# A change to a kernel

A Trainium2 kernel in Tile. Each change is traced through the code before it is run; then its result is given, and at the end why.

## The inputs

From the reference program:

~~~python
D_MODEL = 1024
BATCH = 1
SEQ = 1024
DEPTH = 2
MLA_HEADS = 6
MLA_Q_RANK = 384
MLA_KV_RANK = 256
MLA_NOPE = 64
MLA_ROPE = 32
MLA_QK = MLA_NOPE + MLA_ROPE
MLA_V = 64
DIFF_HEADS = 4
DIFF_QK = 64
DIFF_V = 2 * DIFF_QK
GQA_HEADS = 6
GQA_KV_HEADS = 2
GQA_GROUP = GQA_HEADS // GQA_KV_HEADS
GQA_DIM = 64
GRID_W = 64
Q_BLOCK = 128
ROPE_THETA = 10000.0
EPS = 1e-6
FFN_HIDDEN = -(-(8 * D_MODEL) // (3 * 256)) * 256
IN_SIZES = [
    MLA_Q_RANK, MLA_KV_RANK, MLA_ROPE,
    DIFF_HEADS * 2 * DIFF_QK, DIFF_HEADS * 2 * DIFF_QK, DIFF_HEADS * DIFF_V,
    GQA_HEADS * GQA_DIM, GQA_KV_HEADS * GQA_DIM, GQA_KV_HEADS * GQA_DIM,
]
IN_WIDTH = sum(IN_SIZES)
IN_OFFSETS = [int(v) for v in np.cumsum(IN_SIZES)[:-1]]
MIX_WIDTH = MLA_HEADS * MLA_V + DIFF_HEADS * DIFF_V + GQA_HEADS * GQA_DIM
kernel_name = "hybrid_mla_diff_axialgqa_encoder"
_drawn_inputs = setup_inputs
def setup_inputs(seed: int = 0) -> dict:
    key = jax.random.key(seed)
    ks = jax.random.split(key, 24)
    L = DEPTH
    return {
        "x": jax.random.normal(ks[0], (BATCH, SEQ, D_MODEL), jnp.float32),
        "attn_norm": _gain(ks[1], (L, D_MODEL)),
        "w_in": _normal(ks[2], (L, D_MODEL, IN_WIDTH), D_MODEL ** -0.5),
        "mla_q_norm": _gain(ks[3], (L, MLA_Q_RANK)),
        "mla_w_uq": _normal(ks[4], (L, MLA_Q_RANK, MLA_HEADS * MLA_QK), MLA_Q_RANK ** -0.5),
        "mla_kv_norm": _gain(ks[5], (L, MLA_KV_RANK)),
        "mla_w_ukv": _normal(ks[6], (L, MLA_KV_RANK, MLA_HEADS * (MLA_NOPE + MLA_V)), MLA_KV_RANK ** -0.5),
        "mla_q_gain": _gain(ks[7], (L, MLA_QK)),
        "mla_k_gain": _gain(ks[8], (L, MLA_QK)),
        "diff_q_gain": _gain(ks[9], (L, DIFF_QK)),
        "diff_k_gain": _gain(ks[10], (L, DIFF_QK)),
        "diff_lq1": _normal(ks[11], (L, DIFF_QK), 0.1),
        "diff_lk1": _normal(ks[12], (L, DIFF_QK), 0.1),
        "diff_lq2": _normal(ks[13], (L, DIFF_QK), 0.1),
        "diff_lk2": _normal(ks[14], (L, DIFF_QK), 0.1),
        "diff_out_gain": _gain(ks[15], (L, DIFF_V)),
        "gqa_q_gain": _gain(ks[16], (L, GQA_DIM)),
        "gqa_k_gain": _gain(ks[17], (L, GQA_DIM)),
        "w_o": _normal(ks[18], (L, MIX_WIDTH, D_MODEL), MIX_WIDTH ** -0.5),
        "ffn_norm": _gain(ks[19], (L, D_MODEL)),
        "w_gate_up": _normal(ks[20], (L, D_MODEL, 2 * FFN_HIDDEN), D_MODEL ** -0.5),
        "w_down": _normal(ks[21], (L, FFN_HIDDEN, D_MODEL), FFN_HIDDEN ** -0.5),
    }
def setup_inputs(seed=0):
    import zlib
    import numpy as np
    out = dict(_drawn_inputs(seed))
    spreads = {}
    factors = {'mla_q_norm': 8.0,
     'mla_kv_norm': 8.0,
     'mla_q_gain': 8.0,
     'mla_k_gain': 8.0,
     'diff_q_gain': 4.562,
     'diff_k_gain': 4.201,
     'diff_lq1': 3.384,
     'diff_out_gain': 4.359,
     'gqa_q_gain': 8.0,
     'gqa_k_gain': 8.0,
     'ffn_norm': 3.144}
    for name, (base, spread) in spreads.items():
        noise = np.random.default_rng([zlib.crc32(name.encode()), seed]).standard_normal(out[name].shape)
        drawn = base * np.exp(spread * noise) if base else spread * noise
        out[name] = __import__('jax').numpy.asarray(drawn.astype(out[name].dtype))
    for name, factor in factors.items():
        out[name] = (out[name] * factor).astype(out[name].dtype)
    return out
~~~

## The kernel

This version passes the check below. Parts that the changes do not touch are left out, as marked.

~~~python
import math
from contextlib import ExitStack
from itertools import zip_longest
import numpy as np
import concourse.bass as bass
import concourse.tile as tile
from concourse import mybir
from concourse._compat import with_exitstack
from concourse.masks import make_identity
F32 = mybir.dt.float32
F32R = mybir.dt.float32r
I32 = mybir.dt.int32
# ... lines 13 to 15 left out
PSUM = bass.MemoryType.PSUM
P = 128
D = 1024
S = 1024
TT = S // P
KT = D // P
L = 2
EPS = 1e-6
HM, QR, KVR, NOPE, ROPE, VM = 6, 384, 256, 64, 32, 64
# ... lines 25 to 29 left out
MIX = HM * VM + HD * 2 * DD + HG * DG
KO = MIX // P
# ... lines 32 to 34 left out
def tables():
# ... lines 36 to 38 left out
        )
        a = pos.astype(np.float32)[:, None] * inv.astype(np.float32)[None, :]
        return np.cos(a).astype(np.float32), np.sin(a).astype(np.float32)
    pos = np.arange(S)
    cm, sm = cs(pos, ROPE)
    cd, sd = cs(pos, DD)
    cr, sr = cs(pos // 64, DG // 2)
    cc, sc = cs(pos % 64, DG // 2)
    t = [cm, cm, -sm, sm], [cd, cd], [-sd, sd], [cr, cr, cc, cc], [-sr, sr, -sc, sc]
    t = [t[0][:2], t[0][2:], *t[1:]]
    t = [np.concatenate(x, axis=1).reshape(TT, P, -1).transpose(1, 0, 2).reshape(P, -1) for x in t]
    return np.ascontiguousarray(np.concatenate(t, axis=1))
T_MLA, T_DIFF, T_GQA = 0, 2 * TT * ROPE, 2 * TT * (ROPE + DD)
@with_exitstack
def encoder(ctx: ExitStack, tc: tile.TileContext, a: dict, out: bass.AP):
    nc = tc.nc
    ve, ac, po, pe, sy = nc.vector, nc.scalar, nc.gpsimd, nc.tensor, nc.sync
    const = ctx.enter_context(tc.tile_pool(name="const", bufs=1))
    lay = ctx.enter_context(tc.tile_pool(name="lay", bufs=2))
    banks = {}
    def psum(t, o):
        if banks:
            banks["pool"].release()
        banks["pool"] = tc.alloc_tile_pool(name="psp", bufs=2, space=PSUM, reuse_waits="tile")
        banks["t"], banks["o"] = t, o
    dram = ctx.enter_context(tc.tile_pool(name="dram", bufs=2, space=bass.MemoryType.DRAM))
    def ps_s(name):
        return banks["pool"].tile([P, 2, 512], F32, tag="s", name=name)
    def ps_t(name):
        return banks["pool"].tile([P, 512], F32, tag="t", name=name, bufs=banks["t"])
    def ps_o(name, n=512):
# ... lines 70 to 78 stand in the diff
    po.memset(ones, 1.0)
    epsd = const.tile([P, 1], F32, name="epsd")
    po.memset(epsd, EPS)
    def f(t):
        return t.bitcast(F32)
    def place(pool, *tags):
        for tag, n, dt, bufs in tags:
            pool.tile([P, n], dt, tag=tag, name=tag, bufs=bufs)
    def split(h, lo, src, hi_eng=None, lo_eng=None):
        (hi_eng or ac.copy)(h, src)
        (lo_eng or ve).tensor_tensor(out=lo, in0=src, in1=f(h), op=ALU.subtract)
    def newton(pool, v, n, tag):
        i = pool.tile([P, n], I32, tag=tag + "i", name="i")
        h = pool.tile([P, n], F32, tag=tag + "h", name="h")
        t = pool.tile([P, n], F32, tag=tag + "t", name="t")
        r = pool.tile([P, n], F32, tag=tag + "r", name="r")
        ve.tensor_scalar(i, v.bitcast(I32), 1, None, ALU.arith_shift_right)
        ve.tensor_scalar(r.bitcast(I32), i, -1, 0x5F3759DF, ALU.mult, ALU.add)
        ve.tensor_scalar(h, v, -0.5, None, ALU.mult)
        for _ in range(3):
            ve.tensor_tensor(out=t, in0=r, in1=r, op=ALU.mult)
            ve.tensor_tensor(out=t, in0=t, in1=h, op=ALU.mult)
            ve.scalar_tensor_tensor(out=r, in0=t, scalar=1.5, in1=r, op0=ALU.add, op1=ALU.mult)
        return r
    def rsq(pool, ssq, n, inv, scale, tag):
        v = pool.tile([P, n], F32, tag=tag + "v", name="v")
        ve.tensor_scalar(v, ssq, inv, EPS, ALU.mult, ALU.add)
        r = newton(pool, v, n, tag)
        if scale != 1.0:
            ve.tensor_scalar(r, r, float(scale), None, ALU.mult)
        return r
    def gain_cols(src, n, name):
        t = lay.tile([P, n], F32, tag=name, name=name)
        sy.dma_start(out=t, in_=src.rearrange("(k p) -> p k", p=P))
        return t
    def mm3(ps, xh, xl, wh, wl, first, last, more=False):
        pe.matmul(ps, xl, wh, start=first, stop=False, skip_group_check=more)
        pe.matmul(ps, xh, wl, start=False, stop=False, skip_group_check=more)
        pe.matmul(ps, xh, wh, start=False, stop=last, skip_group_check=more)
    def layer_gains(l):
        lam_init = 0.8 - 0.6 * math.exp(-0.3 * l)
        g_ffn = gain_cols(a["ffn_norm"][l], KT, "g_ffn")
# ... lines 121 to 123 left out
        sy.dma_start(out=g_do, in_=a["diff_out_gain"][l].unsqueeze(1))
        ve.tensor_scalar_mul(g_do, g_do, 1.0 - lam_init)
        return g_ffn, g_cq, g_ckv, g_do
    def neg_lambda(l):
        lam_init = 0.8 - 0.6 * math.exp(-0.3 * l)
        lq = lay.tile([64, 4], F32, tag="lq", name="lq")
        for i, n in enumerate(("diff_lq1", "diff_lq2", "diff_lk1", "diff_lk2")):
            sy.dma_start(out=lq[:, i : i + 1], in_=a[n][l].unsqueeze(1))
# ... lines 132 to 136 left out
        ac.activation(le, pl_[:, 0:2], AF.Exp)
        nlam = lay.tile([P, 1], F32, tag="nlam", name="nlam")
        ve.tensor_tensor(out=nlam, in0=le[:, 1:2], in1=le[:, 0:1], op=ALU.subtract)
# ... lines 140 to 142 left out
    xpool = tc.alloc_tile_pool(name="x0", bufs=1, side="right", reuse_waits="tile")
    X = xpool.tile([P, TT, D], F32, name="X")
    xin = a["x"][0]
    for l in range(L):
        here, there = ("right", "left") if l % 2 == 0 else ("left", "right")
        qm = dram.tile([2, HM, QK, S], F32, tag="qm", name="qm")
        km = dram.tile([2, HM, QK, S], F32, tag="km", name="km")
        vm = dram.tile([HM, P, TT * 2 * VM], F32, tag="vm", name="vm")
        qd = dram.tile([2, 2 * HD, DD, S], F32, tag="qd", name="qd")
        kd = dram.tile([2, 2 * HD, DD, S], F32, tag="kd", name="kd")
        vd = dram.tile([HD, P, TT * 4 * DD], F32, tag="vd", name="vd")
        qg = dram.tile([2, HG, DG, S], F32, tag="qg", name="qg")
        kg = dram.tile([2, KVG, DG, S], F32, tag="kg", name="kg")
        vg = dram.tile([KVG, P, TT * 2 * DG], F32, tag="vg", name="vg")
        cqd = dram.tile([2, QR, S], F32, tag="cqd", name="cqd")
        ckd = dram.tile([2, KVR, S], F32, tag="ckd", name="ckd")
        od = dram.tile([TT, MIX, 2 * P], F32, tag="od", name="od")
        xnp = tc.alloc_tile_pool(name=f"xn{l}", bufs=1, side=there, reuse_waits="tile")
        bp = tc.alloc_tile_pool(name=f"b{l}", bufs=2, side=there, reuse_waits="tile")
# ... lines 162 to 164 left out
        def weights(src, nk, n, meanwhile=None):
            hs, ls = [], []
            for k0 in range(0, nk, 2):
# ... lines 168 to 170 left out
                raw = bp.tile([P, kn, n], F32, tag="wraw", name="wraw", bufs=2, padded_shape=[P, 2, 384])
                sy.dma_start(out=raw, in_=src[:, k0 : k0 + kn, :])
                h = bp.tile([P, kn, n], F32R, tag="wh", name="wh", bufs=6, padded_shape=[P, 2, 384])
                lo = bp.tile([P, kn, n], F32R, tag="wl", name="wl", bufs=6, padded_shape=[P, 2, 384])
                split(h, lo, raw, lo_eng=ve if meanwhile and k0 % 4 else po)
                hs += [h[:, i, :] for i in range(kn)]
                ls += [lo[:, i, :] for i in range(kn)]
            return hs, ls
        XT = [[xnp.tile([P, KT, 512], F32R, name=f"x{c}{g}") for c in "hl"] for g in (1, 0)][::-1]
        rx = []
        def x_features(g):
            for j in range(KT):
                pt = ps_t("pt") if j % 2 else ps_o("pt")
                for i in range(4):
                    pe.transpose(pt[:, i * P : (i + 1) * P], X[:, 4 * g + i, j * P : (j + 1) * P], ident)
                h, lo = (t[:, j, :] for t in XT[g])
                ac.activation(h, pt, AF.Copy, scale=g_attn[:, j : j + 1])
                ve.scalar_tensor_tensor(
                    out=lo, in0=pt, scalar=g_attn[:, j : j + 1], in1=f(h), op0=ALU.mult, op1=ALU.subtract
                )
        def x_norm(g):
            ssq = [bp.tile([P, 4], F32, tag=f"xssq{c}", name="ssq") for c in range(2)]
            for i in range(4):
                for c in range(2):
                    sq = bp.tile([P, 512], F32, tag=f"tab{c}", name="sq")
                    ac.activation(
                        sq, X[:, 4 * g + i, c * 512 : (c + 1) * 512], AF.Square, accum_out=ssq[c][:, i : i + 1]
# ... lines 198 to 200 left out
        def load_x(g):
            if l == 0:
                for tt in range(4 * g, 4 * g + 4):
                    sy.dma_start(out=X[:, tt, :], in_=xin[tt * P : (tt + 1) * P, :])
        def r_of(tt):
            return rx[tt // 4][:, tt % 4 : tt % 4 + 1]
        g_attn = gain_cols(a["attn_norm"][l], KT, "g_attn")
        load_x(0)
        w_cq = weights(w_in[:, :, C_CQ : C_CQ + QR], KT, QR, lambda: load_x(1))
        x_features(0)
        x_norm(0)
        g_ffn, g_cq, g_ckv, g_do = layer_gains(l)
        def gain_row(name):
            src = a[name][l]
            t = bp.tile([P, src.shape[0]], F32, tag=name, name=name, bufs=1)
            sy.dma_start(out=t, in_=src.partition_broadcast(P))
# ... lines 217 to 220 left out
        krr = bp.tile([P, TT, ROPE], F32, bufs=1, name="krr")
        krs = bp.tile([P, TT, 1], F32, bufs=1, name="krs")
# ... lines 223 to 228 left out
        def project(x, nk, w, n, emit):
            (xh, xl), (wh, wl) = x, w
            for tp in range(TT // 2):
                ps = ps_s("psb")
                for i in range(2):
                    for k in range(nk):
                        mm3(
                            ps[:, i, :n], xh(k, 2 * tp + i), xl(k, 2 * tp + i), wh[k], wl[k],
                            k == 0, k == nk - 1,
                        )
                for i in range(2):
                    emit(2 * tp + i, ps[:, i, :n])
# ... lines 241 to 248 left out
        def tabs(gain, off, width, half):
# ... lines 250 to 257 left out
            for i, g in enumerate((gr, gs)):
                t = bp.tile([P, TT * width], F32, tag=f"tab{i}", name="tab", padded_shape=[P, TT * 64])
                sy.dma_start(
                    out=t, in_=a["tables"][:, off + i * TT * width : off + (i + 1) * TT * width]
                )
                t = t.rearrange("p (t x) -> p t x", x=width)
                ve.tensor_tensor(out=t, in0=t, in1=g.unsqueeze(1).to_broadcast([P, TT, width]), op=ALU.mult)
                out.append(t)
            return out
        def rope(raw, half, C, Sn, dst, tmp):
            shape = list(raw.shape)
            C, Sn = (t.unsqueeze(1).to_broadcast(shape) for t in (C, Sn))
            cut = slice(0, half), slice(half, 2 * half)
            ve.tensor_tensor(out=dst, in0=raw, in1=C, op=ALU.mult)
            for c in range(2):
                ve.tensor_tensor(
                    out=tmp[:, :, cut[c]], in0=raw[:, :, cut[1 - c]], in1=Sn[:, :, cut[c]], op=ALU.mult
# ... lines 275 to 281 left out
        def out_features(g, t, pieces, gains=None):
            for j, (c0, w, rows) in enumerate(pieces):
                pt = ps_t("pt")
                for i in range(4):
                    pe.transpose(pt[:w, i * P : (i + 1) * P], t[:, i, c0 : c0 + w], ident)
                h = bp.tile([P, 512], F32R, tag="sth", name="sth")[:w]
                lo = bp.tile([P, 512], F32R, tag="stl", name="stl")[:w]
                if gains is None:
                    ac.copy(h, pt[:w])
                    ve.tensor_tensor(out=lo, in0=pt[:w], in1=f(h), op=ALU.subtract)
                else:
                    gj = gains[:w, j : j + 1]
                    ac.activation(h, pt[:w], AF.Copy, scale=gj)
                    ve.scalar_tensor_tensor(
                        out=lo, in0=pt[:w], scalar=gj, in1=f(h), op0=ALU.mult, op1=ALU.subtract
                    )
                for part, st in ((0, h), (1, lo)):
                    sy.dma_start(out=rows[part][:, g * 512 : (g + 1) * 512], in_=f(st))
        def finish(g, t, ssq, nh, width, pieces, scaled):
            n = 4 * nh
            r = rsq(bp, ssq.rearrange("p t h -> p (t h)"), n, 1.0 / width, 1.0, "q")
            if scaled:
                rv = r.rearrange("p (t h) -> p t h", h=nh)[:, :, :scaled]
                ve.tensor_scalar(rv, rv, float(width**-0.5), None, ALU.mult)
            tv = t.rearrange("p t (h x) -> p (t h) x", x=width)
            po.tensor_tensor(
                out=tv, in0=tv, in1=r.unsqueeze(2).to_broadcast([P, n, width]), op=ALU.mult
            )
            later.append([LAG, lambda: out_features(g, t, pieces)])
        def rotate64(raw, t, tmp, h0, h1, C, Sn, half, tt):
            for b in range(0, 64, 2 * half):
                rv, tv, mv = (
                    x.rearrange("p (h x) -> p h x", x=64)[:, h0:h1, b : b + 2 * half]
                    for x in (raw, t, tmp)
                )
                rope(rv, half, C[:, tt, b : b + 2 * half], Sn[:, tt, b : b + 2 * half], tv, mv)
        def heads64(col, nh, extra, tables, half, pieces, scaled, emit_extra=None):
            n = nh * 64
            w = weights(w_in[:, :, col : col + n + extra], KT, n + extra)
            state = {}
            def emit(tt, ps):
# ... lines 323 to 325 left out
                raw, tmp, sq = work("raw", n), work("tmp", n), work("sq", n)
                ac.activation(raw, ps[:, :n], AF.Copy, scale=r_of(tt))
                for h0, h1, (C, Sn) in tables:
                    rotate64(raw, t, tmp, h0, h1, C, Sn, half, tt)
                po.tensor_tensor(out=t, in0=t, in1=tmp, op=ALU.add)
                ac.activation(sq, raw, AF.Square)
                ve.tensor_reduce(ssq, sq.rearrange("p (h x) -> p h x", x=64), axis=AX.X, op=ALU.add)
# ... lines 333 to 336 left out
            return project(xn, KT, w, n + extra, emit)
        def emit_v(nh, width, dst, normed=False):
            def emit(tt, ps):
# ... lines 340 to 342 left out
                if normed:
                    split(v[:, :, 0, :], v[:, :, 1, :], pv)
                else:
                    ac.activation(v[:, :, 0, :], pv, AF.Copy, scale=r_of(tt))
                    ve.scalar_tensor_tensor(
                        out=v[:, :, 1, :], in0=pv, scalar=r_of(tt), in1=f(v[:, :, 0, :]),
                        op0=ALU.mult, op1=ALU.subtract,
                    )
                sy.dma_start(
# ... lines 352 to 357 left out
        def down(w, n, keep, gains, dst, extra):
            state = {}
            def emit(tt, ps):
# ... lines 361 to 367 left out
                ac.activation(work("sq", keep), t[:, i, :], AF.Square, accum_out=ssq[:, i : i + 1])
# ... lines 369 to 375 left out
            return project(xn, KT, w, n, emit)
        def latent(src, nk):
            out = []
            for part in range(2):
                tiles = []
                for k in range(nk):
                    for th in range(2):
                        t = ops.tile([P, 512], F32R, tag="ab"[part], name="lat")
                        sy.dma_start(
                            out=f(t), in_=src[part, k * P : (k + 1) * P, th * 512 : (th + 1) * 512]
# ... lines 386 to 389 left out
        def mla_q(c, tables):
# ... lines 391 to 393 left out
            def emit(tt, ps):
                if tt % 4 == 0:
                    state["t"], state["ssq"] = halves(n, 3)
                raw, tmp, sq = work("raw", n), work("tmp", n), work("sq", n)
                ac.copy(raw, ps)
                rv, tv, mv, sv = (
                    x.rearrange("p (h x) -> p h x", x=QK)
                    for x in (raw, state["t"][:, tt % 4, :], tmp, sq)
                )
                po.tensor_tensor(
                    out=tv[:, :, :NOPE], in0=rv[:, :, :NOPE],
                    in1=gq_m[:, :NOPE].unsqueeze(1).to_broadcast([P, 3, NOPE]), op=ALU.mult,
# ... lines 406 to 410 left out
                po.tensor_tensor(
                    out=tv[:, :, NOPE:], in0=tv[:, :, NOPE:], in1=mv[:, :, NOPE:], op=ALU.add
                )
                ac.activation(sq, raw, AF.Square)
                ve.tensor_reduce(state["ssq"][:, tt % 4, :], sv, axis=AX.X, op=ALU.add)
# ... lines 416 to 419 left out
        def mla_kv(c):
# ... lines 421 to 424 left out
            def emit(tt, ps):
# ... lines 426 to 428 left out
                raw, sq = work("raw", 3 * NOPE), work("sq", 3 * NOPE)
                rv, sv = (x.rearrange("p (h x) -> p h x", x=NOPE) for x in (raw, sq))
                tv = state["t"][:, tt % 4, :].rearrange("p (h x) -> p h x", x=QK)
                ssq = state["ssq"][:, tt % 4, :]
                ac.copy(rv, pv[:, :, :NOPE])
                po.tensor_tensor(
                    out=tv[:, :, :NOPE], in0=rv,
                    in1=gk_m[:, :NOPE].unsqueeze(1).to_broadcast([P, 3, NOPE]), op=ALU.mult,
                )
                ve.tensor_copy(tv[:, :, NOPE:], krr[:, tt, :].unsqueeze(1).to_broadcast([P, 3, ROPE]))
                ac.activation(sv, rv, AF.Square)
                ve.tensor_reduce(ssq, sv, axis=AX.X, op=ALU.add)
# ... lines 441 to 446 left out
        def kr_extra(tt, ps):
            raw, tmp = work("krraw", ROPE, ROPE), work("krtmp", ROPE, ROPE)
            ac.activation(raw, ps[:, KVR : KVR + ROPE], AF.Copy, scale=r_of(tt))
            kr = krr[:, tt, :].unsqueeze(1)
            rope(raw.unsqueeze(1), ROPE // 2, tk[0][:, tt, :], tk[1][:, tt, :], kr, tmp.unsqueeze(1))
            po.tensor_tensor(out=kr, in0=kr, in1=tmp.unsqueeze(1), op=ALU.add)
            ac.activation(tmp, raw, AF.Square, accum_out=krs[:, tt, :])
# ... lines 454 to 457 left out
        def diff_v(c):
            w = weights(w_in[:, :, C_DV + 256 * c : C_DV + 256 * (c + 1)], KT, 256)
            return project(xn, KT, w, 256, emit_v(2, P, vd[2 * c : 2 * c + 2]))
# ... lines 461 to 469 left out
        xpool.release()
        ops = tc.alloc_tile_pool(name=f"o{l}", bufs=10, side=here, reuse_waits="tile")
# ... lines 472 to 479 left out
        w_ckv = weights(w_in[:, :, C_CKV : C_CKV + KVR + ROPE], KT, KVR + ROPE)
# ... lines 481 to 491 left out
        bp.release()
        xnp.release()
        def wo_half(c, raws, out):
            for tile_of, ks in raws:
                raw = tile_of().rearrange("p (k x) -> p k x", x=512)[:, : len(ks), :]
                sy.dma_start(
                    out=raw,
# ... lines 499 to 502 left out
                for i in range(len(ks)):
                    h = ops.tile([P, 512], F32R, tag="a", name="woh")
                    lo = ops.tile([P, 512], F32R, tag="b", name="wol")
                    split(h, lo, raw[:, i, :], lo_eng=po if len(out) % 3 == 2 else ve)
                    out.append((h, lo))
# ... lines 508 to 510 left out
        dp = tc.alloc_tile_pool(name=f"d{l}", bufs=2, side=here, reuse_waits="tile")
        pa = tc.alloc_tile_pool(name=f"pa{l}", bufs=2, side=here, reuse_waits="tile")
        os = []
        def o_load(t, tt, ks):
            return sy.dma_start(out=f(t[:, ks, :]), in_=od[tt].rearrange("(k p) c -> p k c", p=P)[:, ks, :])
        def o_tile(pool, tt):
            return pool.tile([P, KO, 2 * P], F32R, tag="o", name="o")
        psum(3, 1)
        with tc.tile_pool(name=f"c{l}", bufs=2, side=there, reuse_waits="tile") as cp:
            QB = 256
            n = QB // P
            def stacked(t, parts, rows, cols):
                for r, src in enumerate(parts):
                    sy.dma_start(out=f(t[r * rows : (r + 1) * rows, :]), in_=src[:, cols])
                return t[: rows * len(parts)]
            def load_k(k, rows, tag):
                out = []
                for i in range(2):
                    orders = [[k[0], k[1]]] if 2 * rows <= P else [[k[0]], [k[1]]]
                    out.append(
                        [
                            stacked(
                                ops.tile([P, 512], F32R, tag=tag, name="k"), o, rows,
                                slice(i * 512, (i + 1) * 512),
# ... lines 535 to 539 left out
            def load_q(q, rows, b, tag, first):
                orders = [[q[0], q[1]], [q[1], q[0]]] if 2 * rows <= P else [[q[0]], [q[1]]]
                cols = slice(b.qb * QB, (b.qb + 1) * QB)
                def tile_():
                    if first:
                        return ops.tile([P, QB], F32R, tag="first", name="q", bufs=6)
                    return cp.tile([P, QB], F32R, tag="q" + tag, name="q", bufs=8 if tag == "a" else 6)
                return [stacked(tile_(), o, rows, cols) for o in orders]
            def v_tiles(src, tag, bufs):
                out = []
                for i in range(src.shape[1] // 1024):
                    t = cp.tile([P, 1024], F32R, tag="v" + tag, name="v", bufs=bufs)
                    sy.dma_start(out=f(t), in_=src[:, i * 1024 : (i + 1) * 1024])
                    out.append(t)
                return out
            def soft(q, k, i):
                ps = ps_s("sc")
                cut = slice(i * P, (i + 1) * P)
                for half, kk in enumerate(k):
                    products = ((1, 0), (0, 1), (0, 0)) if len(kk) == 2 else ((1, 0), (0, 0))
                    for at, (x, y) in enumerate(products):
                        pe.matmul(
                            ps[:, half, :], q[x][:, cut], kk[y], start=at == 0, stop=at == len(products) - 1
# ... lines 563 to 567 left out
                ve.tensor_reduce(nm, pf, axis=AX.X, op=ALU.max, negate=True)
                ac.activation(p, pf, AF.Exp, bias=nm, accum_out=s)
# ... lines 570 to 574 left out
            def spread(p, ph, pl, i):
                for b in range(2):
                    if b:
                        yield
                    pt = ps_t("ptc")
                    for k in range(4):
                        pe.transpose(
                            pt[:, k * P : (k + 1) * P], p[:, (4 * b + k) * P : (4 * b + k + 1) * P], ident
                        )
                    pv = pt.rearrange("p (k q) -> p k q", q=P)
                    h = ph[:, 4 * b : 4 * b + 4, i * P : (i + 1) * P]
                    ac.copy(h, pv)
                    ve.tensor_tensor(
                        out=pl[:, 4 * b : 4 * b + 4, i * P : (i + 1) * P], in0=pv, in1=f(h),
                        op=ALU.subtract,
                    )
            def save(o, rows, row0, q0):
# ... lines 592 to 594 left out
                split(t[:, :, 0, :], t[:, :, 1, :], ov, lo_eng=po)
                sy.dma_start(
# ... lines 597 to 599 left out
            class Single:
# ... lines 601 to 609 left out
                def front(self, b, i):
                    p, s = soft(b.q, self.kk, i)
                    r = recip(s)
                    po.tensor_scalar(p, p, r, 1.0, ALU.mult, ALU.mult)
                    yield p
                def products(self, b):
                    for k in range(TT):
# ... lines 617 to 619 left out
                def finish(self, b, ps):
                    t = cp.tile([64, QB], F32, tag="os", name="ot", bufs=1)
                    ac.copy(t, ps[64:128, :])
# ... lines 623 to 625 left out
            class Diff:
# ... lines 627 to 629 left out
                def load(self):
# ... lines 631 to 633 left out
                    self.vv = [
                        t[:, k * 2 * P : (k + 1) * 2 * P].rearrange("p (c x) -> p c x", c=2)
                        for t in v_tiles(vd[self.h], "a", 3)
                        for k in range(TT // 2)
# ... lines 638 to 643 left out
                def front(self, b, i):
# ... lines 645 to 651 left out
                    po.tensor_scalar(c, s0, nlam, 1.0, ALU.mult, ALU.mult)
                    po.tensor_scalar(b.es[:, i : i + 1], s0, s0, EPS, ALU.mult, ALU.mult)
                    po.tensor_scalar(p1, p1, c, r1, ALU.mult, ALU.mult)
                    po.tensor_tensor(out=p0, in0=p0, in1=p1, op=ALU.add)
                    yield p0
                def products(self, b):
                    for k in range(TT):
# ... lines 659 to 661 left out
                def finish(self, b, ps):
                    o = cp.tile([P, QB], F32, tag="oo", name="oo", bufs=3)
                    sq = cp.tile([P, QB], F32, tag="osq", name="osq")
                    ac.copy(o, ps)
                    ac.activation(sq, o, AF.Square)
# ... lines 667 to 673 left out
                    ve.scalar_tensor_tensor(
                        out=v, in0=pm[:, :n], scalar=1.0 / P, in1=b.es, op0=ALU.mult, op1=ALU.add
# ... lines 676 to 680 left out
                    for i in range(n):
                        po.tensor_scalar(dg[:, i * P : (i + 1) * P], ident, r[:, i : i + 1], 1.0, ALU.mult, ALU.mult)
                    for _ in range(3):
                        yield
                    pb = ps_t("pb")[:, :QB]
                    pe.matmul(pb, ones, dg, start=True, stop=True)
                    ve.scalar_tensor_tensor(
                        out=o, in0=o, scalar=g_do, in1=pb, op0=ALU.mult, op1=ALU.mult
# ... lines 689 to 702 left out
            def stream(heads):
# ... lines 704 to 707 left out
                for j, b in enumerate(blocks):
# ... lines 709 to 745 left out
            at = 0
            def one_spread():
                if not spreads and lagging:
                    b, i = lagging.pop(0)
                    if i == 0:
                        pool = pa if b.head.tag == "a" else cp
                        b.ph = pool.tile([P, TT, QB], F32R, tag="ph" + b.head.tag, name="ph")
                        b.pl = pool.tile([P, TT, QB], F32R, tag="pl" + b.head.tag, name="pl")
                    spreads.append((b, i, spread(b.p.pop(i), b.ph, b.pl, i), 0))
                if spreads:
                    b, i, parts, half = spreads.pop()
                    next(parts, None)
                    if not half:
                        spreads.append((b, i, parts, 1))
                    elif i == n - 1:
                        m = list(b.head.products(b))
                        products.extend((b, x, y, j == 0, j == len(m) - 1) for j, (x, y) in enumerate(m))
            wo = []
            OL = 6
            WO_AT = (14, 12, 10, 7, 5, 3)
            def p_raw():
                return cp.tile([P, S], F32, tag="p", name="raw", bufs=7)
            wo_parts = wo_half(0, [(p_raw, ks) for ks in ((3, 4), (5, 6), (7, 8), (0, 1), (9,), (2,))], wo)
            while lagging or spreads or products or ends:
                done = front()
                whole = done is not False and not (fronts or twice[0])
                twice[0] = done is False
                if done is not False:
                    if at == total - OL:
                        pa.release()
                        dq = tc.alloc_tile_pool(name=f"dq{l}", bufs=3, side=here, reuse_waits="tile")
                        for tt in range(5):
                            os.append(o_tile(dp if tt < 2 else dq, tt))
                            o_load(os[tt], tt, slice(0, LATE))
                    if total - at in WO_AT:
                        next(wo_parts, None)
                    at += 1
                    for e in list(ends):
                        if next(e, ends) is ends:
                            ends.remove(e)
                value_products(9 if whole else 6)
# ... lines 787 to 803 stand in the diff
            if tp < 3:
                os.append(o_scratch(tp))
                o_load(os[5 + tp], 5 + tp, slice(0, KO))
            sy.dma_start(
                out=X[:, 2 * tp : 2 * tp + 2, :],
                in_=xin[2 * tp * P : 2 * (tp + 1) * P, :].rearrange("(t p) d -> p t d", p=P),
            )
        def mix(ps, o, w):
            for i in range(KO):
                mm3(ps, o[:, i, :P], o[:, i, P:], *w[i], i == 0, i == KO - 1)
        def add(ps, tt, c):
            cs = slice(c * 512, (c + 1) * 512)
# ... lines 816 to 822 stand in the diff
        dp.release()
        dp = tc.alloc_tile_pool(name=f"e{l}", bufs=2, side=here, reuse_waits="tile")
        np_ = tc.alloc_tile_pool(name=f"n{l}", bufs=2, side=there, reuse_waits="tile")
        w_gu = a["w_gate_up"][l].rearrange("(k p) (g n) -> p g k n", p=P, g=2)
        def gate_raw(ft):
            raw = gr.tile([P, 2, KT, P], F32, tag="graw", name="graw")
            for g in range(2):
                sy.dma_start(out=raw[:, g, :, :], in_=w_gu[:, g, :, ft * P : (ft + 1) * P])
            return raw.rearrange("p g k n -> p (g k n)")
        raws = {}
        w = []
        def g_raw():
            return gr.tile([P, 2, KT, P], F32, tag="graw", name="raw").rearrange("p a b c -> p (a b c)")
        for _ in wo_half(1, [(g_raw, ks) for ks in ((3, 4, 5), (6, 7, 8), (0, 1), (9,), (2,))], w):
            pass
        def norm_rows(tts):
            n = len(tts)
            ssq = np_.tile([P, n], F32, tag="nssq", name="ssq")
            for i, tt in enumerate(tts):
                sy.dma_start(out=xd[tt * P : (tt + 1) * P, :], in_=X[:, tt, :])
                junk = np_.tile([P, D], F32, tag="junk", name="junk", bufs=1)
# ... lines 844 to 881 stand in the diff
        def sub(out, x, y, eng=ve):
            eng.tensor_tensor(out=out, in0=x, in1=y, op=ALU.subtract)
        def plus(out, x, y, eng=ve):
# ... lines 885 to 906 stand in the diff
            return tiles
        firsts = {}
        for ft in range(2):
            raw = raws[ft]
            for i, name in enumerate(("A11", "A12")):
# ... lines 912 to 928 stand in the diff
            product(pb, w("A12"), XB["B21"], True)
            plus(p1, pb, p1)
            ac.activation(p1, p1, AF.Silu)
# ... lines 932 to 938 stand in the diff
            product(pa_, w("S2"), XB["T2"], False)
            ac.copy(u2, pa_)
            product(pc, w("S1"), XB["T1"], True)
            product(pa_, w("S3"), XB["T3"], False)
            ac.copy(u3, pa_)
            plus(u3, pc, u3)
            product(pa_, w("A22"), XB["T4"], False)
            ve.tensor_tensor(out=h[:, :512], in0=pa_, in1=p1, op=ALU.mult)
            product(pc, w("S4"), XB["B22"], False)
            plus(u2, pc, u2)
            ac.activation(u2, u2, AF.Silu)
            ve.tensor_tensor(out=h[:, 512:], in0=u2, in1=u3, op=ALU.mult)
            return h
        for k in range(KT // 2):
            token_sums(k)
        for ft in range(2):
            begin(ft, lambda name: firsts[ft, name])
        np_.release()
        xpool.release()
        w0p.release()
        wr = tc.alloc_tile_pool(name=f"wr{l}", bufs=2, side=there, reuse_waits="tile")
        place(wr, ("gh", 512, F32R, 9), ("gl", 512, F32R, 9), ("ws", 2048, F32, 1), ("hs", 2048, F32, 1))
        def gate_weights(ft):
            raw = raws.pop(ft) if ft in raws else gate_raw(ft)
            a11, a12, a21, a22 = (raw[:, i * 512 : (i + 1) * 512] for i in range(4))
            ws = wr.tile([P, 2048], F32, tag="ws", name="ws", bufs=1)
            s1, s2, s3, s4 = (ws[:, i * 512 : (i + 1) * 512] for i in range(4))
            plus(s1, a21, a22)
            sub(s2, s1, a11)
            sub(s3, a11, a21)
            sub(s4, a12, s2)
            out = {}
            of = {"A11": a11, "A12": a12, "S2": s2, "S1": s1, "S3": s3, "A22": a22, "S4": s4}
            for name, src in of.items():
                if (ft, name) in firsts:
                    out[name] = firsts[ft, name]
                    continue
                tiles = [wr.tile([P, 512], F32R, tag="g" + c, name="w" + c, bufs=9) for c in "hl"]
                out[name] = w_split(src, tiles)
            return out
        NP = FT // 2
        hd = dram.tile([7, NP, P, 512], F32, tag="hd", name="hd")
        HB = {b: hd[i] for i, b in enumerate(("A11", "A12", "A22", "S1", "S2", "S3", "S4"))}
        hs = []
        for ft in range(FT):
            ws = gate_weights(ft)
            if ft not in begun:
                begin(ft, lambda name: ws[name])
            hs.append(end(ft, lambda name: ws[name]))
            if ft % 2:
                p, (h1, h2) = ft // 2, hs
                hs = []
                a11, a21, a12, a22 = h1[:, :512], h1[:, 512:], h2[:, :512], h2[:, 512:]
                t = wr.tile([P, 2048], F32, tag="hs", name="hs", bufs=1)
                s1, s2, s3, s4 = (t[:, i * 512 : (i + 1) * 512] for i in range(4))
                plus(s1, a21, a22)
                sub(s2, s1, a11)
                sub(s3, a11, a21)
                sub(s4, a12, s2)
                for b, src in (("A11", a11), ("A12", a12), ("A22", a22), ("S1", s1), ("S2", s2), ("S3", s3), ("S4", s4)):
                    sy.dma_start(out=HB[b][p], in_=src)
        wr.release()
        gr.release()
        xbp.release()
        tp_.release()
# ... lines 1004 to 1031 stand in the diff
            def b_sum(name):
                if name in sums or name[0] == "B":
                    return b_raw(name)
                x, y = {
# ... lines 1036 to 1051 stand in the diff
                ("A11", "B11", "a", True, (0, 0)), ("A12", "B21", "c", True, (0, 0)),
                ("S2", "T2", "a", False, (0, 1)), ("S1", "T1", "c", True, (1, 1)),
                ("S3", "T3", "a", False, (1, 1)), ("A22", "T4", "a", False, (1, 0)),
                ("S4", "B22", "c", False, (0, 1)),
# ... lines 1056 to 1072 stand in the diff
            xin = out[0]
        else:
            xin = dram.tile([S, D], F32, tag="xs", name="xs", bufs=1)
        for tt in range(TT):
            sy.dma_start(out=xin[tt * P : (tt + 1) * P, :], in_=X[:, tt, :])
    xpool.release()
    banks["pool"].release()
_INS = [
    "x", "attn_norm", "w_in", "mla_q_norm", "mla_w_uq", "mla_kv_norm", "mla_w_ukv", "mla_q_gain",
    "mla_k_gain", "diff_q_gain", "diff_k_gain", "diff_lq1", "diff_lk1", "diff_lq2", "diff_lk2",
    "diff_out_gain", "gqa_q_gain", "gqa_k_gain", "w_o", "ffn_norm", "w_gate_up", "w_down",
]
def kernel(**inputs):
    import concourse.bacc as bacc
    from concourse.bass_utils import run_bass_kernel_spmd
    nc = bacc.Bacc("TRN2", target_bir_lowering=False, num_devices=1)
    arrays, aps = {}, {}
    given = {n: np.ascontiguousarray(inputs[n]) for n in _INS}
    given["tables"] = tables()
    for n, v in given.items():
        arrays[f"in_{n}"] = v
        aps[n] = nc.dram_tensor(f"in_{n}", v.shape, F32, kind="ExternalInput").ap()
    out = nc.dram_tensor("out_y", (1, S, D), F32, kind="ExternalOutput").ap()
    with tile.TileContext(nc, schedule_with_timeline_sim=True) as tc:
        encoder(tc, aps, out)
    r = run_bass_kernel_spmd(nc, [arrays], core_ids=[0])
    return r.results[0]["out_y"]
~~~

## The check

Each version is built for the chip and then run in the instruction-level simulator with its race detector on. The run must end, and the outputs must be finite and agree with the reference within bounds. A version can fail by a data race, a semaphore race, a deadlock, NaN or inf, wrong values, a read of memory that it has not written, or a refusal by the build. The simulator fills memory that was never written with NaN and refuses most reads of bytes that still belong to an earlier tile. Tile gives a tile its slot at its first write; tiles of one tag take their slots in the order in which the code first writes them, while other ready work may be reordered; a deadlock over slots is found when the kernel is built.

## Change 1, to the kernel above

~~~diff
--- before.py
+++ after.py
@@ -70,9 +70,11 @@
         return banks["pool"].tile([P, n], F32, tag="o", name=name, bufs=banks["o"])
     def psum_one():
         banks["pool"].release()
-        banks["pool"] = tc.alloc_tile_pool(name="psu", bufs=8, space=PSUM, reuse_waits="tile")
+        banks["pool"] = tc.alloc_tile_pool(name="psu", bufs=3, space=PSUM, reuse_waits="tile")
     def ps_u(name):
         return banks["pool"].tile([P, 512], F32, tag="u", name=name)
+    def ps_v(name):
+        return banks["pool"].tile([P, 512], F32, tag="v", name=name, bufs=5)
     ident = const.tile([P, P], F32, name="ident")
     make_identity(nc, ident)
     ones = const.tile([P, P], F32, name="ones")
@@ -787,17 +789,14 @@
                 for _ in range(2 if whole else 1):
                     one_spread()
         xbp = tc.alloc_tile_pool(name=f"xb{l}", bufs=1, side=there, reuse_waits="tile")
-        BH = xbp.tile([P, 3, KT // 2, 512], F32R, name="BH")
-        BL = xbp.tile([P, 3, KT // 2, 512], F32R, name="BL")
-        B11, B21, B22 = range(3)
+        XB = {b: xbp.tile([P, 2, KT // 2, 512], F32R, name=b) for b in ("B11", "B21", "B22")}
         gr = tc.alloc_tile_pool(name=f"gr{l}", bufs=2, side=there, reuse_waits="tile")
         xpool = tc.alloc_tile_pool(name=f"y{l}", bufs=1, side=there, reuse_waits="tile")
         X = xpool.tile([P, TT, D], F32, name="X")
         xd = dram.tile([S, D], F32, tag="xd", name="xd")
         def o_scratch(i):
-            t = (BH if i < 2 else BL).rearrange("p b k t -> p (b k t)")
-            t = t[:, i % 2 * KO * 2 * P : (i % 2 + 1) * KO * 2 * P]
-            return t.rearrange("p (k c) -> p k c", c=2 * P)
+            t = XB[("B11", "B21", "B22")[i]].rearrange("p c k t -> p (c k t)")
+            return t[:, : KO * 2 * P].rearrange("p (k c) -> p k c", c=2 * P)
         for tt in range(5):
             o_load(os[tt], tt, slice(LATE, KO))
         for tp in range(TT // 2):
@@ -816,7 +815,7 @@
             ve.tensor_tensor(out=X[:, tt, cs], in0=ps, in1=X[:, tt, cs], op=ALU.add)
         psum_one()
         for tt in range(TT):
-            ps = ps_u("psd")
+            ps = ps_u("psd") if tt % 2 else ps_v("psd")
             mix(ps, os[tt], wo)
             add(ps, tt, 0)
         dq.release()
@@ -844,38 +843,36 @@
                 ac.activation(junk, X[:, tt, :], AF.Square, accum_out=ssq[:, i : i + 1])
             r = rsq(np_, ssq, n, 1.0 / D, 1.0, "n")
             for i, tt in enumerate(tts):
-                po.tensor_scalar(X[:, tt, :], X[:, tt, :], r[:, i : i + 1], 1.0, ALU.mult, ALU.mult)
+                ve.tensor_scalar(X[:, tt, :], X[:, tt, :], r[:, i : i + 1], 1.0, ALU.mult, ALU.mult)
         def features(g, j):
-            pt = ps_u("pt")
+            pt = ps_v("pt")
             for i in range(4):
                 pe.transpose(pt[:, i * P : (i + 1) * P], X[:, 4 * g + i, j * P : (j + 1) * P], ident)
             return pt
         def block_split(b, j, pt, k):
-            h = BH[:, b, k, :]
+            h = XB[b][:, 0, k, :]
             ac.activation(h, pt, AF.Copy, scale=g_ffn[:, j : j + 1])
             ve.scalar_tensor_tensor(
-                out=BL[:, b, k, :], in0=pt, scalar=g_ffn[:, j : j + 1], in1=f(h), op0=ALU.mult, op1=ALU.subtract
+                out=XB[b][:, 1, k, :], in0=pt, scalar=g_ffn[:, j : j + 1], in1=f(h), op0=ALU.mult, op1=ALU.subtract
             )
         for tt in range(TT):
-            o = o_scratch(tt - 2) if 2 <= tt < 6 else o_tile(dp, tt)
+            o = o_scratch(tt - 2) if 2 <= tt < 5 else o_tile(dp, tt)
             load = o_load(o, tt, slice(0, KO))
             if tt in (4, 6):
                 with tc.issue_after(load.ins):
                     raws[tt // 2 - 2] = gate_raw(tt // 2 - 2)
-            ps = ps_u("psd")
+            ps = ps_u("psd") if tt % 2 else ps_v("psd")
             mix(ps, o, w)
             add(ps, tt, 1)
             if tt % 2:
                 norm_rows([tt - 1, tt])
                 if tt == 5:
                     for j in range(KT):
-                        block_split(B11 if j < 4 else B21, j, features(0, j), j % 4)
+                        block_split("B11" if j < 4 else "B21", j, features(0, j), j % 4)
         dp.release()
         ops.release()
-        T1, T2, T3, T4 = range(4)
         xtp = tc.alloc_tile_pool(name=f"xt{l}", bufs=1, side=here, reuse_waits="tile")
-        TH = xtp.tile([P, 4, KT // 2, 512], F32R, name="TH")
-        TL = xtp.tile([P, 4, KT // 2, 512], F32R, name="TL")
+        XB |= {t: xtp.tile([P, 2, KT // 2, 512], F32R, name=t) for t in ("T2", "T1", "T3", "T4")}
         tp_ = tc.alloc_tile_pool(name=f"tp{l}", bufs=2, side=here, reuse_waits="tile")
         place(tp_, ("p1", 512, F32, 2), ("u2", 512, F32, 2), ("u3", 512, F32, 2), ("h", S, F32, 3))
         w0p = tc.alloc_tile_pool(name=f"w0{l}", bufs=2, side=here, reuse_waits="tile")
@@ -885,22 +882,24 @@
             eng.tensor_tensor(out=out, in0=x, in1=y, op=ALU.add)
         def token_sums(k):
             x, y = (tp_.tile([P, 2, 512], F32, tag="h", name="tok", bufs=3) for _ in range(2))
-            t1, t2, t4, b22 = x[:, 0, :], x[:, 1, :], y[:, 0, :], y[:, 1, :]
-            t3 = tp_.tile([P, 512], F32, tag="u2", name="t3")
+            t1, t2, t3, t4 = x[:, 0, :], x[:, 1, :], y[:, 0, :], y[:, 1, :]
+            b11 = tp_.tile([P, 512], F32, tag="u2", name="b11")
+            b12 = tp_.tile([P, 512], F32, tag="u3", name="b12")
+            j = k + KT // 2
+            g1, g2 = g_ffn[:, k : k + 1], g_ffn[:, j : j + 1]
+            def less(out, pt, g, x):
+                ve.scalar_tensor_tensor(out=out, in0=pt, scalar=g, in1=x, op0=ALU.mult, op1=ALU.subtract)
+            ac.activation(b11, features(0, k), AF.Copy, scale=g1)
             pt = features(1, k)
-            ac.activation(t3, pt, AF.Copy, scale=g_ffn[:, k : k + 1])
-            j = k + KT // 2
+            less(t1, pt, g1, b11)
+            ac.activation(b12, pt, AF.Copy, scale=g1)
             pt = features(1, j)
-            block_split(B22, j, pt, k)
-            ac.activation(b22, pt, AF.Copy, scale=g_ffn[:, j : j + 1])
-            sub(t1, t3, f(BH[:, B11, k, :]))
-            sub(t1, t1, f(BL[:, B11, k, :]))
-            sub(t2, b22, t1)
-            sub(t3, b22, t3)
-            sub(t4, f(BH[:, B21, k, :]), t2)
-            plus(t4, t4, f(BL[:, B21, k, :]))
-            for t, src in ((slice(T1, T3), x), (T3, t3), (T4, t4)):
-                split(TH[:, t, k, :], TL[:, t, k, :], src)
+            less(t2, pt, g2, t1)
+            less(t3, pt, g2, b12)
+            block_split("B22", j, pt, k)
+            less(t4, features(0, j), g2, t2)
+            for t, src, eng in (("T2", t2, po), ("T1", t1, po), ("T3", t3, po), ("T4", t4, ve)):
+                split(XB[t][:, 0, k, :], XB[t][:, 1, k, :], src, lo_eng=eng)
         def w_split(raw, tiles):
             h, lo = tiles
             split(h, lo, raw)
@@ -912,17 +911,13 @@
                 tiles = [w0p.tile([P, 512], F32R, tag=f"{c}{i}", name="w" + c) for c in "hl"]
                 firsts[ft, name] = w_split(raw[:, i * 512 : (i + 1) * 512], tiles)
         def product(ps, w, x, start):
-            (wh, wl), (xh, xl) = w, x
+            (wh, wl), (xh, xl) = w, (x[:, 0], x[:, 1])
             for k in range(KT // 2):
                 cut = slice(k * P, (k + 1) * P)
                 mm3(ps, wh[:, cut], wl[:, cut], xh[:, k, :], xl[:, k, :], start and k == 0, k == KT // 2 - 1, not start)
-        def xblock(h, lo, b):
-            return h[:, b], lo[:, b]
-        XB = {b: xblock(BH, BL, i) for i, b in enumerate(("B11", "B21", "B22"))}
-        XB |= {b: xblock(TH, TL, i) for i, b in enumerate(("T1", "T2", "T3", "T4"))}
         begun = {}
         def begin(ft, w):
-            pa_, pb = ps_u("psa"), ps_u("psb2")
+            pa_, pb = ps_u("psa"), ps_v("psb2")
             p1 = tp_.tile([P, 512], F32, tag="p1", name="p1")
             product(pa_, w("A11"), XB["B11"], True)
             ac.copy(p1, pa_)
@@ -932,7 +927,7 @@
             begun[ft] = pa_, p1
         def end(ft, w):
             pa_, p1 = begun.pop(ft)
-            pc = ps_u("psc")
+            pc = ps_v("psc")
             u2 = tp_.tile([P, 512], F32, tag="u2", name="u2")
             u3 = tp_.tile([P, 512], F32, tag="u3", name="u3")
             h = tp_.tile([P, S], F32, tag="h", name="h", bufs=3)
@@ -1004,28 +999,23 @@
         xtp.release()
         xpool = tc.alloc_tile_pool(name=f"x{l + 1}", bufs=1, side=there, reuse_waits="tile")
         X = xpool.tile([P, TT, D], F32, name="X")
-        for tp in range(TT // 2):
-            sy.dma_start(
-                out=X[:, 2 * tp : 2 * tp + 2, :],
-                in_=xd[2 * tp * P : 2 * (tp + 1) * P, :].rearrange("(t p) d -> p t d", p=P),
-            )
-        fp = tc.alloc_tile_pool(name=f"f{l}", bufs=2, side=there, reuse_waits="tile")
-        NC = 4
-        place(
-            fp, ("t", NC * 512, F32, 2), ("ar", NC * 512, F32, 2), ("br", NC * 512, F32, 5),
-            ("ah", NC * 512, F32R, 2), ("al", NC * 512, F32R, 2), ("bh", NC * 512, F32R, 2), ("bl", NC * 512, F32R, 2),
-        )
+        fp = tc.alloc_tile_pool(name=f"f{l}", bufs=1, side=there, reuse_waits="tile")
+        op_ = tc.alloc_tile_pool(name=f"g{l}", bufs=1, side=here, reuse_waits="tile")
+        NC, SETS = 4, 3
+        place(fp, *((t, NC * 512, F32, b) for t, b in (("t", 2), ("ar0", 1), ("b1", 1), ("br", 4), ("ar1", 1))))
+        place(op_, *((f"{t}{i}", NC * 512, F32R, 1) for i in range(SETS) for t in ("ah", "al", "bh", "bl")))
+        at = 0
         w_d = a["w_down"][l].rearrange("(n two p) d -> two p n d", two=2, p=P)
         for p0 in range(0, NP, NC):
             n = min(NC, NP - p0)
-            def tile_(tag, dt=F32, bufs=2):
-                t = fp.tile([P, NC * 512], dt, tag=tag, name=tag, bufs=bufs)
+            def tile_(pool, tag, dt=F32, bufs=1):
+                t = pool.tile([P, NC * 512], dt, tag=tag, name=tag, bufs=bufs)
                 return t[:, : n * 512].rearrange("p (n c) -> p n c", c=512)
             sums = {}
             def b_raw(name):
                 if name not in sums:
                     i, c = int(name[1]) - 1, int(name[2]) - 1
-                    t = tile_("br", bufs=5)
+                    t = tile_(fp, "b1") if name == "B11" else tile_(fp, "br", bufs=4)
                     sy.dma_start(out=t, in_=w_d[i, :, p0 : p0 + n, c * 512 : (c + 1) * 512])
                     sums[name] = t
                 return sums[name]
@@ -1036,16 +1026,16 @@
                     "T1": ("B12", "B11"), "T2": ("B22", "T1"), "T3": ("B22", "B12"), "T4": ("B21", "T2")
                 }[name]
                 x, y = b_sum(x), b_sum(y)
-                t = tile_("t")
+                t = tile_(fp, "t", bufs=2)
                 sub(t, x, y)
                 sums[name] = t
                 return t
             def operand(tag, raw):
-                h, lo = tile_(tag + "h", F32R), tile_(tag + "l", F32R)
+                h, lo = (tile_(op_, f"{tag}{c}{at % SETS}", F32R) for c in "hl")
                 split(h, lo, raw)
                 return h, lo
             def a_raw(name):
-                t = tile_("ar")
+                t = tile_(fp, f"ar{at % 2}")
                 sy.dma_start(out=t, in_=HB[name][p0 : p0 + n].rearrange("n p c -> p n c"))
                 return t
             steps = (
@@ -1056,17 +1046,26 @@
             )
             acc = {}
             for an, bn, bank, start, (row, c) in steps:
-                (ah, al), (bh, bl) = operand("a", a_raw(an)), operand("b", b_sum(bn))
+                raw = a_raw(an), b_sum(bn)
+                if at < 4:
+                    tp = (0, 1, 2, 3)[at]
+                    sy.dma_start(
+                        out=X[:, 2 * tp : 2 * tp + 2, :],
+                        in_=xd[2 * tp * P : 2 * (tp + 1) * P, :].rearrange("(t p) d -> p t d", p=P),
+                    )
+                (ah, al), (bh, bl) = operand("a", raw[0]), operand("b", raw[1])
+                at += 1
                 cs = slice(c * 512, (c + 1) * 512)
                 for tt in range(TT // 2):
                     if start:
-                        acc[bank, tt] = ps_u("psy")
+                        acc[bank, tt] = ps_u("psy") if bank == "a" and tt < 3 else ps_v("psy")
                     ps = acc[bank, tt]
                     tok = slice(tt * P, (tt + 1) * P)
                     for i in range(n):
                         mm3(ps, ah[:, i, tok], al[:, i, tok], bh[:, i, :], bl[:, i, :], start and i == 0, i == n - 1, not start)
                     x = X[:, tt + TT // 2 * row, cs]
                     plus(x, ps, x)
+        op_.release()
         fp.release()
         psum(2, 2)
         if l == L - 1:
~~~

### Trace

1. The hunks in order.
   - The `psu` pool goes from 8 banks of tag `u` to `u` 3 plus `v` 5.
   - `BH`/`BL` become three `XB` tiles `[P, 2, 4, 512]`, and `o_scratch` serves three scratches instead of four.
   - The `psd` tiles alternate between `v` and `u`.
   - `norm_rows` scales on `ve`, and `features` takes `v`.
   - `TH`/`TL` become four `XB` tiles, and `token_sums` takes its differences from PSUM.
   - `product`, `begin` and `end` use `XB` directly; `pb` and `pc` move to `v`.
   - In the down projection, the loop loading all of `X` from `xd` goes. Pool `fp` is re-tagged, `op_` is added with three operand sets, and a counter `at` issues one `X` load per step for `at < 4`.
   - `acc` is split between `u` and `v`, and `op_` is released.

2. PSUM count. A `[P, 512]` F32 tile is 2048 bytes, one bank, so 3 + 5 = 8 banks. Two open `begin` calls hold two `pa_` in `u` out of 3, while `pb` and `pc` pass through `v`. In the last phase bank "a" takes `u` for tt 0, 1, 2 and `v` for tt 3, and bank "c" takes four `v`: 3 of `u` and 5 of `v` are live. The next `p0` re-asks in the same order, after the last `plus(x, ps, x)` on each tile. No slot is needed before its holder's last reader is issued, so no cycle appears.

3. Scratches. KO = 1280 / 128 = 10, so a scratch needs 10 * 256 = 2560 elements, and an `XB` tile has 2 * 4 * 512 = 4096. In the first half `os[5..7]` use B11, B21, B22. In the second half tt 2, 3, 4 reload the same three, each after the mix that read it in the first half. tt 0, 1, 5, 6, 7 use `o_tile(dp, tt)`. At tt = 5 `block_split` writes "B11" and "B21", whose last scratch reads are the mixes of tt 2 and 3, already written in the code. "B22" is written only in `token_sums`, after the mix of tt 4. The tracked write-after-read dependencies close this.

4. Do the new sums give the old values? With B11, B12 from features 0..3 of the two token halves and B21, B22 from 4..7: `t1` = B12 - B11; `t2` = g2*pt - t1 = B22 - T1; `t3` = B22 - B12; `t4` = B21 - T2. The old code formed the same four. Each `less` has one PSUM tensor input and one SBUF tensor input, within the Trainium skill's PSUM page limit of one PSUM tensor input for VectorE. The `po` splits read `t1..t3` and `f(h)`, all SBUF, so GpSimd touches no PSUM. Per `k`, `h` needs two of 3 slots, and `u2` and `u3` one of 2 each. The values and engines hold.

5. `norm_rows` on `ve`: `X[:, tt, :]` and the `[P, 1]` scalar `r` lie in SBUF, and the immediate 1.0 is fp32. The `xd` store of the row precedes the in-place scale in code, and the tracked dependency makes the scale wait for it.

6. Space in the last phase. `fp` has 2 + 1 + 1 + 4 + 1 = 9 tiles of 2048 * 4 = 8192 bytes, 73728. `op_` has 12 * 8192 = 98304. `X` is 8 * 1024 * 4 = 32768. The sum is 204800 bytes against about 212992 usable by the SBUF page of the Trainium skill, leaving 8192 for `const` and `lay`. `ident` and `ones` take 1024 together, and the printed `lay` tiles are a few columns each. Some `lay` lines are left out; the printed ones fit.

7. Slots of `fp`. B11 has its own `b1`, and B12, B21, B22 use 3 of 4 `br`. T1 and T2 fill `t`; T3 takes T1's slot after the S1 step; T4 reads T2 and takes T3's slot after T3's split. `ar0`/`ar1` alternate by `at % 2`, the operand sets by `at % 3`. Each reuse waits on earlier-written readers only.

8. Who writes `X` before the first read? `X = xpool.tile([P, TT, D], F32, name="X")` is a new tile, and the loop that filled all eight rows is removed. What is left is `tp = (0, 1, 2, 3)[at]` with `out=X[:, 2 * tp : 2 * tp + 2, :]`. Hence at = 0 writes rows 0 and 1; at = 1 rows 2 and 3; at = 2 rows 4 and 5; at = 3 rows 6 and 7.

9. Who reads? Each step runs `for tt in range(TT // 2)`, that is tt 0..3, with `x = X[:, tt + TT // 2 * row, cs]` and `plus(x, ps, x)`, which reads `x` and writes it. Step at = 0 is `("A11", "B11", "a", True, (0, 0))`: row 0, c 0. It reads rows 0, 1, 2, 3, columns 0..511. Rows 0 and 1 have their load. Could another line have filled rows 2 and 3? The only other printed write to this `X` is the `plus` itself, and the load for those rows comes one step later, after this step's four `plus` calls. The question ends in a failure.

10. Can scheduling rescue it? The DMA of at = 1 follows the `plus` on rows 2 and 3 in code and writes bytes that the `plus` reads and writes, so the tracked dependency forces the DMA after it. The early read is therefore certain on every schedule. The bytes were never written under this tile: they are fresh memory or what an earlier pool on that side left. The DMA would also overwrite the first partial sum of those rows.

11. The other steps. at = 1 is `("A12", "B21", "c", True, (0, 0))`, again rows 0..3, by then loaded. at = 2 is `("S2", "T2", "a", False, (0, 1))`, rows 0..3, columns 512..1023. at = 3 is `("S1", "T1", "c", True, (1, 1))`, rows 4..7, which at = 2 and at = 3 have loaded. Only step 0 is short, by rows 2 and 3.

12. Weighing. PSUM slots, scratches, sums, space and tags all close on the printed lines. The read of `X` rows 2 and 3 by the first step's `plus` precedes any write of them under the new tile, on every schedule, in layer 0. The simulator should stop there, at a read of bytes never written or still another tile's, before wrong sums or NaN could reach an output. The forecast is that failure.

Verdict before the run: it reads memory that it has not written, or goes out of bounds (chance of passing: 3 in 100).

### Result

The version read memory that it had not written, or went out of bounds.

~~~text
RuntimeError: Attempt to read data for sbuf tensor X_16278 (id: 2653) accessed memory that's potentially conflicting with
  - B11_12160 (line 792, id: 2116)
~~~

## Trying a fix

Steps 8 to 10 found it: `X_16278` is the last-phase `X`, and its unloaded rows 2 and 3, bytes 8192 to 16383, likely lie in 16384-byte `B11_12160` (line 792). Rows 0 to 3 need loads at step 0, which moving only the load schedule supplies.

~~~diff
--- before.py
+++ after.py
@@ -1048,6 +1048,5 @@
             for an, bn, bank, start, (row, c) in steps:
                 raw = a_raw(an), b_sum(bn)
-                if at < 4:
-                    tp = (0, 1, 2, 3)[at]
+                for tp in ((0, 1), (2,), (3,))[at] if at < 3 else ():
                     sy.dma_start(
                         out=X[:, 2 * tp : 2 * tp + 2, :],
~~~

Step 0 now loads rows 0 to 3, step 1 rows 4 and 5, step 2 rows 6 and 7. The first reader of rows 4 to 7 is step 3, so every `plus` follows its load and no load overwrites a sum. Space and slots stay unchanged. The remaining risk is a later fault that the early stop hid, in sums, slot order or layer 1; the trace found sums and slots closed, so passing is likely. Chance of passing: 92 in 100.

The patched version passed the check.

The run confirms that the load order was the fault reached: with pairs 0 and 1 at step 0, pair 2 at step 1 and pair 3 at step 2, the check passes. It was not run on a chip. The patch cures the fault and adds no ordering edge beyond the needed loads. It gives up only part of the one-load-per-step spread. The message reports that the bytes read through `X_16278` still belong to `B11_12160`; that they are bytes 8192 to 16383 of that tile stays a "likely", because the placement of the tiles is not printed.

## Why change 1 failed

The rule that decides the case is the simulator's: it refuses most reads of bytes that still belong to an earlier tile, and the read by this `plus` on `ve` is one of them. That the load of rows 2 and 3 comes a step late is seen in the code. Before the change, `for tp in range(TT // 2):` filled all of `X` ahead of the first step. A chip would be harmed (not run): the first sum reads leftover bytes, and the later load overwrites it.

The trace in hindsight. The forecast was right, and steps 8 to 10 decided it. Recounted: 3 + 5 banks; `fp` 9 tiles, 73728 bytes; `op_` 12 tiles, 98304; with `X` 32768 the total is 204800 against about 208 KiB.

Step 6 rests partly on left-out `lay` lines. Step 7 takes a slot order that is not printed. The patched version leaves the pools, tags and splits of steps 2 to 7 as they are, and it passed, so the doubts there close for the simulator.

To carry over. When a loop that fills a whole tile is broken into loads spread over later steps, list for each step the rows it reads and the rows loaded so far; here the first step read four rows and had two.
